# Hybrid transformer stack: attention, state-space scan, gated convolution, three feed-forward layers

A Trainium2 kernel in raw Bass, and a series of changes to it. Each change is traced through the code, then its result is given.

SP streams weight panels into four `raw` slots; ACT copies each panel into a float32r high part, DVE makes the low remainder, and PE adds three products per block in PSUM banks that DVE and ACT drain. The attention stage runs two `Fori` loops of four trips, each trip handling eight units of scores, exponentials, transposes and value products. Beside it, Pool sums eight 768-column modulation slices in the single buffer `ada_acc`, PE spreads each slice into `bank[7]`, and DVE copies it into `mod`. Order between engines comes from hand-counted semaphores, most of them one count per kind of event; Pool, ACT and DVE each have a `Chain` besides, for dependences inside that engine.

## The inputs

The reference program's inputs, by name, type and shape:

~~~text
x: float32 [1, 512, 1024]
norm_gains: float32 [2, 4, 1024]
nsa_w_in: float32 [1, 1024, 2608]
nsa_cmp_pos: float32 [1, 2, 32, 64]
nsa_cmp_w1: float32 [1, 2, 2048, 256]
nsa_cmp_w2: float32 [1, 2, 256, 64]
nsa_w_out: float32 [1, 1024, 1024]
ssd_w_in: float32 [1, 1024, 5152]
ssd_conv_w: float32 [1, 4, 3072]
ssd_conv_b: float32 [1, 3072]
ssd_dt_bias: float32 [1, 32]
ssd_a_log: float32 [1, 32]
ssd_d: float32 [1, 32]
ssd_norm_w: float32 [1, 2048]
ssd_w_out: float32 [1, 2048, 1024]
ffn_w_up: float32 [2, 1024, 5632]
ffn_conv_w: float32 [2, 3, 5632]
ffn_conv_b: float32 [2, 5632]
ffn_w_down: float32 [2, 2816, 1024]
c_2: float32 [1, 1024]
ada_w_2: float32 [1, 1024, 6144]
ada_b_2: float32 [1, 6144]
norm_gains_2: float32 [1, 4, 1024]
conv_w_in_2: float32 [1, 1024, 3072]
conv_w_2: float32 [1, 3, 1024]
conv_w_out_2: float32 [1, 1024, 1024]
attn_w_qkv_2: float32 [0, 1024, 3072]
attn_rel_bias_2: float32 [0, 16, 513]
attn_w_out_2: float32 [0, 1024, 1024]
ffn_w_gate_up_2: float32 [1, 1024, 5632]
ffn_w_down_2: float32 [1, 2816, 1024]
~~~

## The kernel

This version passes the check below. Parts that the changes do not touch are left out, as marked.

~~~python
from contextlib import ExitStack
import numpy as np
import concourse.bass as bass
from concourse import mybir
F32 = mybir.dt.float32
F32R = mybir.dt.float32r
ALU = mybir.AluOpType
ACT = mybir.ActivationFunctionType
AX = mybir.AxisListType
P = 128
S = 512
NT = S // P
D = 1024
KD = D // P
FH = 2816
KF = FH // P
HALF_F = KF // 2
HD = 64
NQ = 8
NC = (S - 32) // 16 + 1
SH = 32
CH = 24
NZ = 16
EPS = 1e-6
NEG = -1e30
QSCALE = HD ** -0.5
ADA_SLICE = 768
ADA_SLICES = 6 * D // ADA_SLICE
PHASES = [
# ... lines 30 to 33 left out
START, COUNT, BLOCKS, PER_TILE, DRAM_AT = {}, {}, {}, {}, {}
PANEL_BLOCKS = []
# ... lines 36 to 45 left out
TOTAL = len(PANEL_BLOCKS)
N8, N11 = _at8, _at11
OPERANDS = [("NSA_IN", 8), ("NSA_OUT", 8), ("UP1", 8), ("DOWN1", KF), ("SSD_IN", 8), ("SSD_OUT", NZ),
            ("UP2", 8), ("DOWN2", KF), ("CONV_IN", 8), ("CONV_OUT", 8), ("UP3", 8), ("DOWN3", KF)]
XT = {}
# ... lines 51 to 54 left out
EV, MV = {}, {}
# ... lines 56 to 65 left out
PARAMS = [("gains", 64), ("gains2", 32), ("ssd_w", CH * 4), ("ssd_b", CH), ("ffn_w", 2 * 44 * 3), ("ffn_b", 2 * 44),
          ("dskip", NZ), ("norm_w", NZ), ("c", KD), ("ada_b", 48), ("pos", 32), ("w2", 256), ("cw", 8 * 3)]
COL = {}
# ... lines 69 to 72 left out
NPAR = _n
class Chain:
    def __init__(self, eng, sem):
        self.eng, self.sem, self.n, self.off = eng, sem, 0, 0
    def __call__(self, ins):
        ins.then_inc(self.sem, 1)
        self.n += 1
        return self.n + self.off
    def wait(self, value=None):
        self.eng.wait_ge(self.sem, self.n + self.off if value is None else value)
def static(i):
    return isinstance(i, int)
def walk(eng, n, step, chain=None, per=0):
# ... lines 86 to 117 left out
def build(nc, w8, w11, xT, params, heads, w_cmp, w_ada, out, stop=None):
    with ExitStack() as ctx:
        def sem(name):
            return ctx.enter_context(nc.semaphore(name))
# ... lines 122 to 134 left out
        RAWW = HALF_F * P
# ... lines 136 to 144 left out
        par = sb("par", [P, NPAR])
        hpar = sb("hpar", [SH, 4])
        small = sb("small", [P, 32])
        csil = sb("csil", [P, KD])
# ... lines 149 to 153 left out
        def at(kb):
            return arena + int(kb * 1024)
# ... lines 156 to 160 left out
        UP = 516
# ... lines 162 to 181 left out
        mcmp = sb("mcmp", [P, NT, NC], F32, at(113))
        stat = sb("stat", [P, 2, 32], F32, at(113.75))
        ada_acc = sb("ada_acc", [P, ADA_SLICE], F32, at(114))
        ada_w = sb("ada_w", [P, 2, ADA_SLICE], F32, at(117))
# ... lines 186 to 189 left out
        ylo = sb("ylo", [P, NZ, S], F32R, at(16))
        xdt = sb("xdt", [P, SH, HD], F32, at(0))
        xdec = sb("xdec", [P, SH, HD], F32, at(8))
        state = sb("state", [P, SH, HD], F32, at(16))
        btok = sb("btok", [P, 4, P], F32, at(24))
        ebuf = sb("ebuf", [P, 2, S], F32, at(26))
        usum = sb("usum", [P, P], F32, at(30))
        smask = sb("smask", [P, P], F32, at(30.5))
        cbuf = sb("cbuf", [P, P], F32, at(31))
        xbuf = sb("xbuf", [P, 2, S], F32, at(112))
        spad = sb("spad", [P, UP], F32, at(116))
        cacc = sb("cacc", [P, 2, S], F32, at(118.25))
        dtt = sb("dtt", [SH, 2, S], F32, at(122.25))
        dtk = sb("dtk", [P, NT, 2, SH], F32, at(126.25))
        acs = sb("acs", [P, 3, SH], F32, at(127.25))
        dw = sb("dw", [SH, 5, S], F32, at(0))
        cc = sb("cc", [P, KD, S], F32, at(32))
        cy = sb("cy", [P, KD, S], F32, at(48))
        yc_hi = sb("yc_hi", [P, KD, S], F32R, at(64))
        yc_lo = sb("yc_lo", [P, KD, S], F32R, at(80))
        m_conv = sb("m_conv", [P, KD, S], F32, at(96))
        cpad = sb("cpad", [P, UP], F32, at(112))
        cyt = sb("cyt", [P, 2, S], F32, at(115))
        bank = [ctx.enter_context(nc.psum_tensor(f"bank{k}", [P, 512], F32)) for k in range(8)]
        stat_ps, bc_ps = bank[5], bank[4]
        s_raw = [sem(f"raw_landed{k}") for k in range(4)]
        s_in = sem("inputs_landed")
        s_const = sem("constants_made")
        s_carry = [sem(f"waits_taken_{e}") for e in ("sp", "dve", "pool")]
        s_hi = sem("weight_hi_made")
        s_lo = sem("weight_lo_made")
        s_pe = sem("panels_multiplied")
        s_ev = sem("in_tiles_taken")
        s_m = sem("out_tiles_taken")
        s_xh = sem("operand_hi_made")
        s_xt = sem("operand_lo_made")
        s_h = sem("residual_updated")
        s_sa = sem("squares_made")
# ... lines 228 to 251 left out
        s_S = sem("scores_made")
        s_sc = sem("scores_masked")
        s_nb = sem("negative_max_made")
        s_e = sem("exps_made")
        s_P = sem("probs_scaled")
        s_T = sem("probs_turned")
        s_tv = sem("turned_kept_dve")
        s_ta = sem("turned_kept_act")
        s_pv = sem("pv_made")
        s_ada_w = [sem(f"ada_w_landed{k}") for k in range(2)]
        s_ada = sem("ada_slices_summed")
        s_adap = sem("ada_slices_spread")
        s_mod = sem("ada_slices_kept")
        s_csil = sem("c_silu")
        s_cacc = sem("conv_sums_made")
        s_cv = sem("conv_silu_made")
        s_dt = sem("dt_steps")
        s_dta = sem("dt_act_steps")
        s_dtp = sem("dt_turned")
        s_dtk = sem("dt_kept")
        s_xtp = sem("x_turned")
        s_xd = sem("x_dt_made")
        s_bt = sem("b_kept")
        s_ac = sem("cumsums_made")
        s_acv = sem("cumsums_kept")
        s_dec = sem("decays_made")
        s_xdec = sem("x_decayed")
        s_cb = sem("cb_made")
        s_cbk = sem("cb_kept")
        s_lb = sem("cumsums_spread")
        s_ein = sem("segments_made")
        s_ee = sem("segment_exps")
        s_xe = sem("spread_exps")
# ... lines 285 to 291 left out
        def col(name, k=0, rows=P):
            c = COL[name] + k
            return par[0:rows, c:c + 1]
        block = ctx.enter_context(nc.Block())
        def psum_ap(t):
            return bank[t][:, :]
        @block.sync
        def _(sp):
            sp.dma_start(h[:, 0:4, :], xT[:, 0:4, :]).then_inc(s_in, 16)
            sp.dma_start(h[:, 4:8, :], xT[:, 4:8, :]).then_inc(s_in, 16)
            sp.dma_start(par[:, :], params).then_inc(s_in, 16)
            sp.dma_start(hpar[:, 0:2], heads).then_inc(s_in, 16)
            def load(name, c, i):
                g = START[name] + c
                nb = BLOCKS[name]
                if g >= 4 or not static(i):
                    sp.wait_ge(s_raw[g % 4], 16 * (g // 4) + 16 * i)
                    if not static(i):
                        sp.sem_inc(s_carry[0], 1)
                    sp.wait_ge(s_lo, g - 3 + 4 * i)
                    if not static(i):
                        sp.sem_inc(s_carry[0], 1)
                src = (w8 if nb == 8 else w11)[DRAM_AT[name] + c + 4 * i]
                sp.dma_start(raw[g % 4][:, 0:nb * P], src).then_inc(s_raw[g % 4], 16)
            for name, n, _, _ in PHASES:
                walk(sp, n, lambda c, i: load(name, c, i))
            sp.wait_ge(s_out, 16 * 8)
        @block.gpsimd
        def _(pool):
# ... lines 321 to 350 left out
            def ada_load(k, s):
                pool.dma_start(ada_w[:, k % 2, :], w_ada[s, k]).then_inc(s_ada_w[k % 2], 16)
# ... lines 353 to 355 left out
            with pool.Fori(0, ADA_SLICES) as s:
                chain.off = s * per
                chain.wait()
                ada_load(0, s)
                ada_load(1, s)
                for k in range(KD):
                    pool.wait_ge(s_ada_w[k % 2], 16 * (k // 2 + 1) + 16 * (KD // 2) * s)
                    if k == 0:
                        pool.wait_ge(s_adap, s)
                    pool.sem_inc(s_carry[2], 1)
                    if k == 0:
                        done = chain(pool.tensor_scalar(ada_acc[:, :], ada_w[:, 0, :], csil[:, 0:1], 1.0,
                                                        ALU.mult, ALU.mult))
                    else:
                        chain(pool.tensor_scalar(ada_w[:, k % 2, :], ada_w[:, k % 2, :], csil[:, k:k + 1], 1.0,
                                                 ALU.mult, ALU.mult))
                        chain.wait()
                        ins = pool.tensor_tensor(ada_acc[:, :], ada_acc[:, :], ada_w[:, k % 2, :], ALU.add)
                        if k < KD - 1:
                            done = chain(ins)
                        else:
                            ins.then_inc(s_ada, 1)
                            pool.wait_ge(s_ada, s + 1)
                            pool.sem_inc(s_carry[2], 1)
                            chain(pool.memset(small[:, 31:32], 0.0))
                    if k + 2 < KD:
                        pool.wait_ge(s_pool, done)
                        ada_load(k + 2, s)
            assert chain.n - before == per, (chain.n - before, per)
            chain.n = before + per * ADA_SLICES
            chain.off = 0
            add_squares(KD)
            add_squares(KD)
            pool.wait_ge(s_pe, START["SSD_IN"] + 41)
            chain(pool.memset(usum[:, :], 1.0))
# ... lines 391 to 398 left out
            for c in range(NT):
                tok = slice(c * P, (c + 1) * P)
                if c < NT - 1:
# ... lines 402 to 405 left out
                    for k in range(4):
                        hs = slice(8 * k, 8 * k + 8)
                        pool.tensor_tensor(xdec[:, hs, :], xdt[:, hs, :],
                                           acs[:, 1, hs].unsqueeze(2).to_broadcast([P, 8, HD]),
                                           ALU.mult).then_inc(s_xdec, 1)
                if c > 0:
# ... lines 412 to 423 left out
        def _(pe):
            def stats_a(q):
                pe.wait_ge(s_sq, q + 1)
                if q:
                    pe.wait_ge(s_ms, q)
                for t in range(NT):
                    mm = pe.matmul(stat_ps[:, t:t + 1], ssum[:, t * P:(t + 1) * P], ones[:, 0:1],
                                   start=True, stop=True)
                mm.then_inc(s_stat, 1)
            def stats_b(q):
                pe.wait_ge(s_diag, q + 1)
                if q:
                    pe.wait_ge(s_rb, q)
                pe.matmul(bc_ps[:, :], ones[:, :], tmp[:, 0, :], start=True, stop=True).then_inc(s_bc, 1)
            def gemm(name, hi, lo, taken, taken_at, q=None, panels=None, others=()):
# ... lines 439 to 443 left out
                def weights(c, i):
                    pe.wait_ge(s_lo, st + c + 1 + 4 * i)
                def bank_free(c, i):
                    t = c // per
                    if not static(i) or t >= nbank:
                        pe.wait_ge(taken, taken_at + t - nbank + 1 + (4 // per) * i)
                def block_of(c, kb, bk):
                    w = (st + c) % 2
                    k = kb + nb * (c % per)
                    first, last = k == 0, k == nb * per - 1
                    cols = slice(kb * P, (kb + 1) * P)
                    pe.matmul(bk, whi[w][:, cols], hi[:, k, :], start=first, stop=False)
                    pe.matmul(bk, whi[w][:, cols], lo[:, k, :], start=False, stop=False)
                    return pe.matmul(bk, wlo[w][:, cols], hi[:, k, :], start=False, stop=last)
                def step(c, i):
                    bk = psum_ap((c // per) % nbank)
                    if c in (0, 1) and static(i) and per == 1:
                        if c == 0:
                            weights(1, 0)
                            for kb in range(nb):
                                pe.wait_ge(s_xt, XT[name] + kb + 1)
                                for cc_ in (0, 1):
                                    mm = block_of(cc_, kb, psum_ap(cc_))
                                    if kb == nb - 1:
                                        mm.then_inc(s_pe, 1)
                            if q is not None:
                                stats_a(q)
                        return
# ... lines 472 to 474 left out
                    for kb in range(nb):
                        if static(i) and c < per:
                            pe.wait_ge(s_xt, XT[name] + kb + nb * c + 1)
                        mm = block_of(c, kb, bk)
                    mm.then_inc(s_pe, 1)
                    if static(i) and c == 2 and q is not None:
                        stats_b(q)
                walk(pe, n, step)
# ... lines 483 to 529 left out
            for j in range(2):
                with pe.Fori(4 * j, 4 * j + 4) as t:
                    def scores(u):
                        qt, a = u // 2, u % 2
                        rows = slice(a * HD, (a + 1) * HD)
                        n = (qt + 1) * P
                        q_ = qst[rows, qt * P:(qt + 1) * P]
                        pe.wait_ge(s_sc, u + 8 * t)
                        pe.matmul(bank[0][:, 0:n], q_, qkv[rows, 12 + j, 0:n], start=True, stop=True)
                        pe.matmul(bank[1][:, 0:n], q_, qkv[rows, 14 + j, 0:n], start=True, stop=True)
                        pe.matmul(bank[2][:, 0:NC], q_, kct[rows, j, :], start=True, stop=True).then_inc(s_S, 1)
                    def turn(u):
                        qt = u // 2
                        pe.wait_ge(s_P, 1 + u + 8 * t)
                        pe.wait_ge(s_tv, u + 8 * t)
                        pe.wait_ge(s_ta, u + 8 * t)
                        for r in range(2):
                            for kb in range(qt + 1):
                                ks = slice(kb * P, (kb + 1) * P)
                                pe.transpose(bank[3 + r][:, ks], pbuf[:, u % 2, r, ks], ident[:, :])
                        pe.transpose(bank[5][0:NC, 0:P], pcmp[:, u % 2, 0:NC], ident[:, :]).then_inc(s_T, 1)
                    def pv(u):
                        qt, a = u // 2, u % 2
                        o = bank[6][a * HD:(a + 1) * HD, qt * P:(qt + 1) * P]
                        pe.wait_ge(s_tv, 1 + u + 8 * t)
                        pe.wait_ge(s_ta, 1 + u + 8 * t)
                        if u == 0:
                            pe.wait_ge(s_xt, XT["NSA_OUT"] + t)
                        g = 2 * j + a
                        for r in range(2):
                            for kb in range(qt + 1):
                                pe.matmul(o, vtok[:, kb, r * 256 + g * HD:r * 256 + (g + 1) * HD],
                                          pt[:, u % 2, r, kb * P:(kb + 1) * P], start=r == 0 and kb == 0, stop=False,
                                          skip_group_check=True)
                        pe.matmul(o, vct[:, g, :], ptc[:, u % 2, :], start=False, stop=True,
                                  skip_group_check=True).then_inc(s_pv, 1)
# ... lines 566 to 569 left out
                            scores(u + 1)
                        turn(u)
                        if u:
                            pv(u - 1)
                    pv(7)
                    pe.wait_ge(s_ada, 1 + t)
                    pe.wait_ge(s_mod, t)
                    for f in range(ADA_SLICE // P):
                        mm = pe.matmul(bank[7][:, f:f + 1], ada_acc[:, f * P:(f + 1) * P], ones[:, 0:1],
                                       start=True, stop=True)
                    mm.then_inc(s_adap, 1)
            outs = [(s_ev, EV["UP1"]), (s_sc, 64), (s_tv, 64), (s_ta, 64)]
            gemm("NSA_OUT", xhi, xlo, s_m, MV["NSA_OUT"], others=outs)
            stats_a(Q_NSA_POST)
# ... lines 584 to 591 left out
            for t in range(NT):
                for r in range(2):
                    mm = pe.transpose(bank[5][:, (2 * t + r) * SH:(2 * t + r + 1) * SH],
                                      dtt[:, r, t * P:(t + 1) * P], ident[0:SH, 0:SH])
            mm.then_inc(s_dtp, 1)
            pe.wait_ge(s_const, 2)
            pe.wait_ge(s_cv, 40)
            pe.wait_ge(s_ev, EV["UP2"])
            for c in range(NT):
# ... lines 601 to 617 left out
                dta = dtk[:, c, 1, :]
                pe.matmul(bank[5][:, 0:SH], usum[:, :], dta, start=True, stop=True)
                pe.matmul(bank[5][:, SH:2 * SH], ones[:, :], dta, start=True, stop=True).then_inc(s_ac, 1)
                pe.wait_ge(s_xd, 4 * (c + 1))
                for g in range(4):
                    G = 4 * c + g
# ... lines 624 to 627 left out
                    for v in range(2):
                        U = 2 * G + v
# ... lines 630 to 642 left out
                    for v in range(2):
                        U = 2 * G + v
# ... lines 645 to 689 left out
        def _(act):
            chain = Chain(act, s_act)
            def weight_hi(g, i):
                if g >= TOTAL:
                    return
                n = PANEL_BLOCKS[g] * P
                act.wait_ge(s_raw[g % 4], 16 * (g // 4 + 1) + 16 * i)
                if g >= 2:
                    act.wait_ge(s_pe, g - 1 + 4 * i)
                act.activation(whi[g % 2][:, 0:n], raw[g % 4][:, 0:n], ACT.Copy).then_inc(s_hi, 1)
            def stats_root(q):
                act.wait_ge(s_ms, q + 1)
                act.activation(root, ms, ACT.Sqrt).then_inc(s_sqrt, 1)
            def stats_keep(q):
                act.wait_ge(s_bc, q + 1)
                act.activation(rstd_b[:, :], bc_ps[:, :], ACT.Copy).then_inc(s_rb, 1)
            added = [0]
            def square(src, j, n):
                need = added[0] + (max(1, j - 2) if j >= 2 else 0)
                if need:
                    act.wait_ge(s_pa, need)
                act.activation(sqr[:, j % 2, :], src, ACT.Square).then_inc(s_sa, 1)
                if j == n - 1:
                    added[0] += n - 1
            def project_in(name, post, q=None, panels=None):
                st = START[name]
                def step(c, i):
                    weight_hi(st + c + 2, i)
                    if q is not None and static(i) and c == 0:
                        stats_root(q)
                        return
                    if q is not None and static(i) and c == 1:
                        stats_keep(q)
                        post(0, 0)
                    post(c, i)
# ... lines 725 to 727 left out
                def step(c, i):
                    weight_hi(st + c + 2, i)
                    if c % per == per - 1:
                        t = c // per
                        act.wait_ge(s_pe, st + c + 1 + 4 * i)
                        act.activation(m[:, t + (4 // per) * i, :], psum_ap(t % (4 if per == 1 else 2)), ACT.Copy)\
                            .then_inc(s_m, 1)
                walk(act, COUNT[name], step)
            def operands(name, gain, updated):
                for j in range(KD):
                    if updated is not None:
                        act.wait_ge(s_h, updated + j + 1)
                    act.activation(xhi[:, j, :], h[:, j, :], ACT.Copy, scale=gain(j)).then_inc(s_xh, 1)
                    square(h[:, j, :], j, KD)
            def ffn_post(gates_before, hidden_before):
                def post(c, i):
                    t = c // 2 + 2 * i
                    if c % 2 == 0:
                        act.wait_ge(s_cg, gates_before + t + 1)
                        act.activation(sg[:, :], tmp[:, 0, :], ACT.Silu).then_inc(s_sg, 1)
                    else:
                        act.wait_ge(s_hid, hidden_before + t + 1)
                        act.activation(hid_hi[:, c // 2 + 2 * i, :], hid[:, :], ACT.Copy).then_inc(s_xh, 1)
# ... lines 751 to 780 left out
            for j in range(2):
                with act.Fori(4 * j, 4 * j + 4) as t:
                    def exps(u):
# ... lines 784 to 791 left out
                        act.activation(pcmp[:, b, 0:NC], pcmp[:, b, 0:NC], ACT.Exp, scale=QSCALE,
                                       bias=stat[:, b, 6:7], accum_out=stat[:, b, 10:11]).then_inc(s_e, 1)
                    def keep(u):
                        n = (u // 2 + 1) * P
                        act.wait_ge(s_T, 1 + u + 8 * t)
                        if u >= 2:
                            act.wait_ge(s_pv, u - 1 + 8 * t)
                        act.activation(ptc[:, u % 2, :], bank[5][0:NC, 0:P], ACT.Copy)
                        act.activation(pt[:, u % 2, 1, 0:n], bank[4][:, 0:n], ACT.Copy).then_inc(s_ta, 1)
                    exps(0)
                    for u in range(8):
# ... lines 803 to 816 left out
            def ssd_post(c, i):
                if c < 40:
                    act.wait_ge(s_cacc, c + 1 + 4 * i)
                    act.activation(ssd_dst(c, i), cacc[:, c % 2, :], ACT.Silu).then_inc(s_cv, 1)
            st = START["SSD_IN"]
            zone = {"z": False}
            def ssd_dst(c, i):
                return zb[:, c - 24 + 4 * i, :] if zone["z"] else cv[:, c + 4 * i, :]
            def ssd_step(c, i):
                weight_hi(st + c + 2, i)
                if static(i) and c == 0:
                    stats_root(Q_SSD_PRE)
                    return
                if static(i) and c == 1:
                    stats_keep(Q_SSD_PRE)
                    ssd_post(0, 0)
                ssd_post(c, i)
# ... lines 834 to 841 left out
            for c in range(NT):
# ... lines 843 to 849 left out
                if c:
                    act.wait_ge(s_stk, 4 * c)
                act.activation(acs[:, 1:3, :], acs[:, 1:3, :], ACT.Exp).then_inc(s_dec, 1)
                for g in range(4):
                    G = 4 * c + g
# ... lines 855 to 858 left out
                    for v in range(2):
                        U = 2 * G + v
# ... lines 861 to 867 left out
            def group_squares(g):
                act.wait_ge(s_yk, 12 + g + 1)
                for j in range(4):
                    square(zb[:, 4 * g + j, :], j, 4)
# ... lines 872 to 900 left out
            def conv_post(c, i):
                if c >= 16:
                    act.wait_ge(s_hid, 2 * KF + NZ + KD + c - 16 + 1)
                    act.activation(yc_hi[:, c - 16, :], cyt[:, c % 2, :], ACT.Copy).then_inc(s_xh, 1)
# ... lines 905 to 913 left out
            def up3_post(c, i):
                if c % 2 == 0:
                    act.wait_ge(s_pe, START["UP3"] + c + 1 + 4 * i)
                    if not static(i) or c >= 2:
                        act.wait_ge(s_hid, base_t + c // 2 + 2 * i)
                    act.activation(sg[:, :], psum_ap(c % 4), ACT.Silu).then_inc(s_sg, 1)
                else:
                    act.wait_ge(s_hid, base_t + c // 2 + 1 + 2 * i)
                    act.activation(hid_hi[:, c // 2 + 2 * i, :], hid[:, :], ACT.Copy).then_inc(s_xh, 1)
# ... lines 923 to 931 left out
        def _(dve):
            chain = Chain(dve, s_dve)
            def weight_lo(g, i):
                if g >= TOTAL:
                    return
                n = PANEL_BLOCKS[g] * P
                dve.wait_ge(s_hi, g + 1 + 4 * i)
                dve.tensor_tensor(wlo[g % 2][:, 0:n], raw[g % 4][:, 0:n], whi[g % 2][:, 0:n].bitcast(F32),
                                  ALU.subtract).then_inc(s_lo, 1)
            def stats(q, width):
                dve.wait_ge(s_stat, q + 1)
                dve.tensor_scalar(ms, stat_ps[:, 0:4], 1.0 / width, EPS, ALU.mult, ALU.add).then_inc(s_ms, 1)
                dve.wait_ge(s_sqrt, q + 1)
                chain(dve.reciprocal(rt, root))
                chain.wait()
                dve.tensor_tensor(tmp[:, 0, :].rearrange("p (a b) -> p a b", a=NT),
                                  ident[:, :].unsqueeze(1).to_broadcast([P, NT, P]),
                                  rt.unsqueeze(2).to_broadcast([P, NT, P]), ALU.mult).then_inc(s_diag, 1)
            def operand_lo(name, j, gain):
                dve.wait_ge(s_xh, XT[name] + j + 1)
                dve.scalar_tensor_tensor(out=xlo[:, j, :], in0=h[:, j, :], scalar=gain(j),
                                         in1=xhi[:, j, :].bitcast(F32), op0=ALU.mult, op1=ALU.subtract)\
                    .then_inc(s_xt, 1)
            def update(q, m, post_gain, name=None, pre_gain=None):
                dve.wait_ge(s_rb, q + 1)
# ... lines 957 to 987 left out
            def ffn_up(name, layer, xt_at, tile_at, q):
                st, ev = START[name], EV[name]
                def lo_of(c, i):
                    dve.wait_ge(s_xh, xt_at + c // 2 + 1 + 2 * i)
                    dve.tensor_tensor(hid_lo[:, c // 2 + 2 * i, :], hid[:, :],
                                      hid_hi[:, c // 2 + 2 * i, :].bitcast(F32), ALU.subtract).then_inc(s_xt, 1)
                def step(c, i):
                    weight_lo(st + c + 2, i)
# ... lines 996 to 1009 left out
                    def wc(tap):
                        return par[:, bass.ds(COL["ffn_w"] + 3 * k + tap, 1)]
# ... lines 1012 to 1039 left out
            def nsa_take(c, i):
                dve.wait_ge(s_pe, c + 1 + 4 * i)
                if static(i) and c == 16:
                    dve.tensor_tensor(gt[:, :], bank[0][0:48, :], rstd_b[0:48, :], ALU.mult).then_inc(s_ev, 1)
                else:
                    dve.tensor_tensor(qkv[:, c + 4 * i, :], psum_ap(c % 4), rstd_b[:, :], ALU.mult)\
                        .then_inc(s_ev, 1)
            def nsa_step(c, i):
                weight_lo(START["NSA_IN"] + c + 2, i)
                if static(i) and c == 0:
                    stats(Q_NSA_PRE, D)
                    return
                if static(i) and c == 1:
                    dve.wait_ge(s_rb, 1)
                    nsa_take(0, 0)
                if static(i) and c > 16:
                    return
                nsa_take(c, i)
# ... lines 1058 to 1086 left out
            for j in range(2):
                before, per = chain.n, 8 * 3 + 2
                with dve.Fori(4 * j, 4 * j + 4) as t:
                    chain.off = (t - 4 * j) * per
                    def masked(u):
                        qt, b = u // 2, u % 2
                        n = (qt + 1) * P
                        dve.wait_ge(s_S, 1 + u + 8 * t)
                        if u >= 2:
                            dve.wait_ge(s_T, u - 1 + 8 * t)
                        dve.sem_inc(s_carry[1], 1)
                        for r in range(2):
                            dve.tensor_tensor_reduce(pbuf[:, b, r, 0:n], bank[r][:, 0:n], mbig[:, S - n:S], 1.0,
                                                     -3e38, ALU.add, ALU.max, stat[:, b, r:r + 1])
                        dve.tensor_tensor_reduce(pcmp[:, b, 0:NC], bank[2][:, 0:NC], mcmp[:, qt, :], 1.0,
                                                 -3e38, ALU.add, ALU.max, stat[:, b, 2:3]).then_inc(s_sc, 1)
                        dve.wait_ge(s_sc, 1 + u + 8 * t)
                        dve.tensor_scalar(stat[:, b, 4:7], stat[:, b, 0:3], -QSCALE, None, ALU.mult)\
                            .then_inc(s_nb, 1)
                    def scaled(u):
                        qt, b = u // 2, u % 2
                        n = (qt + 1) * P
                        dve.wait_ge(s_e, 3 + 3 * u + 24 * t)
                        chain(dve.reciprocal(stat[:, b, 12:15], stat[:, b, 8:11]))
                        hd = (8 * j + 4 * b) - 4 * j
                        gsel = gtok[:, qt, bass.ds(3 * hd + 3 * t + 1, 2)]
                        gcmp = gtok[:, qt, bass.ds(3 * hd + 3 * t, 1)]
                        chain.wait()
                        dve.tensor_tensor(stat[:, b, 16:18], stat[:, b, 12:14], gsel, ALU.mult)
                        if qt == 0:
                            chain(dve.scalar_tensor_tensor(out=stat[:, b, 18:19], in0=stat[:, b, 14:15],
                                                           scalar=rowok[:, 0:1], in1=gcmp,
                                                           op0=ALU.mult, op1=ALU.mult))
                        else:
                            chain(dve.tensor_tensor(stat[:, b, 18:19], stat[:, b, 14:15], gcmp, ALU.mult))
                        chain.wait()
                        chain(dve.tensor_scalar(pcmp[:, b, 0:NC], pcmp[:, b, 0:NC], stat[:, b, 18:19], None,
                                                ALU.mult))
                        dve.tensor_scalar(pbuf[:, b, 0, 0:n], pbuf[:, b, 0, 0:n], stat[:, b, 16:17], None, ALU.mult)
                        dve.tensor_scalar(pbuf[:, b, 1, 0:n], pbuf[:, b, 1, 0:n], stat[:, b, 17:18], None,
                                          ALU.mult).then_inc(s_P, 1)
                    def keep(u):
                        n = (u // 2 + 1) * P
                        dve.wait_ge(s_T, 1 + u + 8 * t)
                        if u >= 2:
                            dve.wait_ge(s_pv, u - 1 + 8 * t)
                        dve.tensor_copy(pt[:, u % 2, 0, 0:n], bank[3][:, 0:n]).then_inc(s_tv, 1)
                    dve.tensor_copy(qst[:, :], qkv[:, t, :]).then_inc(s_qst, 1)
                    masked(0)
# ... lines 1136 to 1141 left out
                    keep(7)
                    dve.wait_ge(s_xh, XT["NSA_OUT"] + 1 + t)
                    chain(dve.tensor_tensor(xlo[:, t, :], bank[6][:, :], xhi[:, t, :].bitcast(F32), ALU.subtract))
                    dve.wait_ge(s_adap, 1 + t)
                    chain(dve.tensor_copy(mod[:, bass.ds(6 * t, 6)], bank[7][:, 0:6]))
                    chain.wait()
                    dve.tensor_copy(stat[:, 0, 30:31], stat[:, 0, 16:17]).then_inc(s_mod, 1)
                    dve.tensor_copy(stat[:, 0, 31:32], stat[:, 0, 16:17]).then_inc(s_xt, 1)
                assert chain.n - before == per, (chain.n - before, per)
                chain.n, chain.off = before + 4 * per, 0
            chain(dve.tensor_tensor(mod[:, :], mod[:, :], par[:, COL["ada_b"]:COL["ada_b"] + 48], ALU.add))
            chain.wait()
            g2 = par[:, COL["gains2"]:COL["gains2"] + 32].rearrange("p (a k) -> p a k", a=4)
# ... lines 1155 to 1165 left out
            chain.wait()
            ffn_up("UP1", 0, XT["DOWN1"], 0, Q_F1_PRE)
            project_out("DOWN1", m_x)
            stats(Q_F1_POST, D)
# ... lines 1170 to 1174 left out
            def ssd_take(c, i):
                dve.wait_ge(s_pe, st + c + 1 + 4 * i)
                if c == 40:
                    dve.tensor_tensor(dw[:, 0, :], bank[0][0:SH, :], rstd_b[0:SH, :], ALU.mult).then_inc(s_ev, 1)
                    return
                if not static(i) or c >= 2:
                    dve.wait_ge(s_cv, c - 1 + 4 * i)
                if zone["z"]:
                    ins = dve.tensor_tensor(cacc[:, c % 2, :], psum_ap(c % 4), rstd_b[:, :], ALU.mult)
                    chain(ins)
                    chain.wait()
                    dve.tensor_copy(small[:, 30:31], rt[:, 0:1]).then_inc(s_ev, 1)
                    dve.tensor_copy(small[:, 29:30], rt[:, 0:1]).then_inc(s_cacc, 1)
                    return
                dve.wait_ge(s_cacc, c + 4 * i)
                dve.tensor_tensor(spad[:, 3:3 + S], psum_ap(c % 4), rstd_b[:, :], ALU.mult).then_inc(s_ev, 1)
                dve.wait_ge(s_ev, ev + c + 1 + 4 * i)
                k = c + 4 * i
                for tap in (3, 2, 1, 0):
                    w = par[:, bass.ds(COL["ssd_w"] + 4 * k + tap, 1)]
                    if tap == 3:
# ... lines 1196 to 1203 left out
                    else:
                        ins.then_inc(s_cacc, 1)
            def ssd_step(c, i):
                weight_lo(st + c + 2, i)
                if static(i) and c == 0:
                    stats(Q_SSD_PRE, D)
                    return
                if static(i) and c == 1:
                    dve.wait_ge(s_rb, Q_SSD_PRE + 1)
                    ssd_take(0, 0)
                ssd_take(c, i)
# ... lines 1215 to 1241 left out
            dve.wait_ge(s_dtp, 1)
            dve.tensor_copy(dtk[:, :, :, :].rearrange("p t r h -> p (t r h)"), bank[5][:, 0:NT * 2 * SH])\
                .then_inc(s_dtk, 1)
            dve.wait_ge(s_dtk, 1)
            dve.wait_ge(s_cv, 40)
            dve.wait_ge(s_const, 2)
            for c in range(NT):
# ... lines 1249 to 1263 left out
                chain.wait()
                dve.tensor_tensor(acs[:, 1, :], acs[:, 2, :], acs[:, 0, :], ALU.subtract).then_inc(s_acv, 1)
                dve.wait_ge(s_dec, c + 1)
                def segments(g, v):
                    U = 8 * c + 2 * g + v
# ... lines 1269 to 1271 left out
                    for k in range(4):
                        hd = 8 * g + 4 * v + k
                        ins = dve.scalar_tensor_tensor(
                            out=ebuf[:, v, k * P:(k + 1) * P], in0=bank[v][:, k * P:(k + 1) * P],
                            scalar=acs[:, 0, hd:hd + 1], in1=smask[:, :], op0=ALU.subtract, op1=ALU.add)
                    ins.then_inc(s_ein, 1)
                def weights(g, v):
                    U = 8 * c + 2 * g + v
                    dve.wait_ge(s_ee, U + 1)
                    dve.wait_ge(s_cbk, 4 * c + g + 1)
                    dve.tensor_tensor(ebuf[:, v, :].rearrange("p (a l) -> p a l", a=4),
                                      ebuf[:, v, :].rearrange("p (a l) -> p a l", a=4),
                                      cbuf[:, :].unsqueeze(1).to_broadcast([P, 4, P]), ALU.mult).then_inc(s_w, 1)
                for g in range(4):
                    G = 4 * c + g
# ... lines 1287 to 1299 left out
                    if c < NT - 1:
# ... lines 1301 to 1305 left out
                        else:
                            chain(dve.tensor_tensor(state[:, hs, :], state[:, hs, :],
                                                    acs[:, 2, hs].unsqueeze(2).to_broadcast([P, 8, HD]), ALU.mult))
                            chain.wait()
                            dve.tensor_tensor(state[:, hs, :], state[:, hs, :], pr, ALU.add).then_inc(s_stk, 1)
            for g in range(4):
# ... lines 1312 to 1316 left out
                for j in range(4 * g, 4 * g + 4):
                    dve.wait_ge(s_xh, XT["SSD_OUT"] + j + 1)
                    dve.tensor_tensor(ylo[:, j, :], zb[:, j, :], yhi[:, j, :].bitcast(F32), ALU.subtract)\
                        .then_inc(s_xt, 1)
            project_out("SSD_OUT", m_x)
            stats(Q_SSD_POST, D)
            update(Q_SSD_POST, m_x, lambda j: col("gains", 40 + j), "UP2", lambda j: col("gains", 48 + j))
            chain(dve.memset(upad[:, :, 0:2], 0.0))
            chain.wait()
            ffn_up("UP2", 1, XT["DOWN2"], KF, Q_F2_PRE)
            project_out("DOWN2", m_x)
            stats(Q_F2_POST, D)
            update(Q_F2_POST, m_x, lambda j: col("gains", 56 + j))
            def modulated(q, f, name):
                stats(q, D)
                dve.wait_ge(s_rb, q + 1)
                def low(j):
                    dve.wait_ge(s_xh, XT[name] + j + 1)
                    dve.scalar_tensor_tensor(out=xlo[:, j, :], in0=tmp[:, j % 2, :],
                                             scalar=mod[:, 24 * f + j:24 * f + j + 1],
                                             in1=xhi[:, j, :].bitcast(F32), op0=ALU.add, op1=ALU.subtract)\
                        .then_inc(s_xt, 1)
                for j in range(KD):
                    if j >= 2:
                        dve.wait_ge(s_xt, XT[name] + j - 1)
                    dve.scalar_tensor_tensor(out=tmp[:, j % 2, :], in0=h[:, j, :], scalar=gmod[:, 2 * f, j:j + 1],
                                             in1=rstd_b[:, :], op0=ALU.mult, op1=ALU.mult).then_inc(s_hid, 1)
                    if j:
                        low(j - 1)
                low(KD - 1)
            modulated(Q_CONV_PRE, 0, "CONV_IN")
# ... lines 1348 to 1350 left out
            def conv_low(t):
                dve.wait_ge(s_xh, XT["CONV_OUT"] + t + 1)
                dve.tensor_tensor(yc_lo[:, t, :], cyt[:, t % 2, :], yc_hi[:, t, :].bitcast(F32), ALU.subtract)\
                    .then_inc(s_xt, 1)
            for c in range(24):
                weight_lo(st + c + 2, 0)
                dve.wait_ge(s_pe, st + c + 1)
                t = c % 8
                if c < 8:
                    dve.tensor_copy(cc[:, t, :], psum_ap(c % 4)).then_inc(s_ev, 1)
                elif c < 16:
                    dve.wait_ge(s_ev, ev + 8)
                    chain.wait()
                    dve.tensor_tensor(cpad[:, 2:2 + S], psum_ap(c % 4), cc[:, t, :], ALU.mult).then_inc(s_ev, 1)
                    dve.wait_ge(s_ev, ev + c + 1)
                    chain(dve.tensor_scalar(cy[:, t, :], cpad[:, 2:2 + S], col("cw", 3 * t + 2), None, ALU.mult))
                    for tap in (1, 0):
                        chain.wait()
                        chain(dve.scalar_tensor_tensor(out=cy[:, t, :], in0=cpad[:, tap:tap + S],
                                                       scalar=col("cw", 3 * t + tap), in1=cy[:, t, :],
                                                       op0=ALU.mult, op1=ALU.add))
                else:
                    chain.wait()
                    if t >= 2:
                        dve.wait_ge(s_xt, XT["CONV_OUT"] + t - 1)
                    chain(dve.tensor_tensor(cyt[:, t % 2, :], psum_ap(c % 4), cy[:, t, :], ALU.mult))
                    chain.wait()
                    dve.tensor_copy(small[:, 28:29], rt[:, 0:1]).then_inc(s_ev, 1)
                    dve.tensor_copy(small[:, 27:28], rt[:, 0:1]).then_inc(s_hid, 1)
                    if t:
                        conv_low(t - 1)
            conv_low(7)
            project_out("CONV_OUT", m_conv)
            stats(Q_CONV_POST, D)
            update(Q_CONV_POST, m_conv, lambda j: gmod[:, 1, j:j + 1])
            modulated(Q_F3_PRE, 1, "UP3")
            st, ev = START["UP3"], EV["UP3"]
            def low3(c, i):
                t = c // 2 + 2 * i
                dve.wait_ge(s_xh, XT["DOWN3"] + 1 + t)
                dve.tensor_tensor(hid_lo[:, t, :], hid[:, :], hid_hi[:, t, :].bitcast(F32), ALU.subtract)\
                    .then_inc(s_xt, 1)
            def step3(c, i):
                weight_lo(st + c + 2, i)
                if c % 2 == 0:
                    if not static(i) or c:
                        low3(c - 2, i)
                    dve.wait_ge(s_sg, 2 * KF + c // 2 + 1 + 2 * i)
                    dve.tensor_copy(small[:, 28:29], rt[:, 0:1]).then_inc(s_ev, 1)
                else:
                    dve.wait_ge(s_pe, st + c + 1 + 4 * i)
                    dve.wait_ge(s_xt, XT["DOWN3"] + c // 2 + 2 * i)
                    chain(dve.tensor_tensor(hid[:, :], psum_ap(c % 4), sg[:, :], ALU.mult))
                    chain.wait()
                    dve.tensor_copy(small[:, 28:29], rt[:, 0:1]).then_inc(s_ev, 1)
                    dve.tensor_copy(small[:, 27:28], rt[:, 0:1]).then_inc(s_hid, 1)
            walk(dve, 44, step3, chain, 2)
            low3(42, 0)
            project_out("DOWN3", m_x)
            stats(Q_F3_POST, D)
            update(Q_F3_POST, m_x, lambda j: gmod[:, 3, j:j + 1])
def pack(inputs):
    v = {k: np.asarray(a) for k, a in inputs.items()}
    def panels(w):
        k, f = w.shape
        return w.reshape(k // P, P, f // P, P).transpose(2, 1, 0, 3).reshape(f // P, P, k)
    def halves(w):
        k, f = w.shape
        w = w.reshape(2, k // 2 // P, P, f // P, P).transpose(3, 0, 2, 1, 4)
        return w.reshape(2 * f // P, P, k // 2)
    def paired(a, b):
        return np.stack([panels(a), panels(b)], 1).reshape(2 * a.shape[1] // P, P, a.shape[0])
# ... lines 1423 to 1444 left out
    def cols(a):
        return a.reshape(-1, P).T
    def taps(a, tiles):
        return a.reshape(a.shape[0], tiles, P).transpose(2, 1, 0).reshape(P, -1)
    def pair_cols(a):
        return np.stack([a[..., FH:].reshape(-1, KF, P), a[..., :FH].reshape(-1, KF, P)], 2).reshape(-1, 2 * FH)
# ... lines 1451 to 1465 left out
def kernel(**inputs):
# ... lines 1467 to 1470 left out
    for name, a in pack(inputs).items():
        arrays[name] = np.ascontiguousarray(a)
        args.append(nc.dram_tensor(name, arrays[name].shape, F32, kind="ExternalInput").ap())
    out = nc.dram_tensor("out_t", (P, KD, S), F32, kind="ExternalOutput").ap()
# ... lines 1475 to 1478 left out
~~~

## The check

Each version is built for the chip and then run in the instruction-level simulator with its race detector on. The run must end, and the outputs must be finite and agree with the reference within bounds. A version can fail by a data race (a PSUM bank conflict among them), a semaphore race, a deadlock, NaN or inf, wrong values, a read of memory that it has not written, or a refusal by the build. The simulator fills memory that was never written with NaN and refuses most reads of bytes that still belong to an earlier tile.

## Change 1, to the kernel above

~~~diff
--- before.py
+++ after.py
@@ -360,8 +360,6 @@
                 ada_load(1, s)
                 for k in range(KD):
                     pool.wait_ge(s_ada_w[k % 2], 16 * (k // 2 + 1) + 16 * (KD // 2) * s)
-                    if k == 0:
-                        pool.wait_ge(s_adap, s)
                     pool.sem_inc(s_carry[2], 1)
                     if k == 0:
                         done = chain(pool.tensor_scalar(ada_acc[:, :], ada_w[:, 0, :], csil[:, 0:1], 1.0,
~~~

The change removes the Pool engine's wait on `s_adap` before the first product of each `ada_acc` slice. Two things are to be checked: whether the PE matmuls into `bank[7]` have read one slice of `ada_acc` before Pool's `k == 0` write starts the next, and whether the PE wait on `s_ada` at `1 + t` admits only the finished sum of slice `t`.

Pool rewrites `ada_acc` from scratch at `k == 0` of each of 8 slices (6144 / 768), then adds seven products; the last add increments `s_ada`. PE reads the buffer with six matmuls, the last of which increments `s_adap`. The deleted wait asked at slice `s` for `s_adap` at `s`, so slice 1 waited for slice 0 to be read. The waits printed in the loop now are on `s_ada_w`, on `s_ada`, on `s_pool` and on the chain, all raised by Pool's own instructions or its DMAs. After slice 0, Pool goes straight on into the same 768 columns.

PE's trip 0 goes through its attention units to `pv(7)` before it reaches `pe.wait_ge(s_ada, 1 + t)`, which asks for 1. That is a lower bound: counts 2 and 3 satisfy it equally. It orders the matmuls behind slice 0's final add and behind nothing later. Pool's adds for later slices therefore have no order against PE's read of `ada_acc`, and `bank[7]` can receive another slice's partial sums.

Verdict: it fails with a data race.

Result: the version failed with a data race.

~~~text
RaceCondition: Single-core race (core 0)
READ(ada_acc_98) without proper synchronization with prior op WRITE(ada_acc_98) which is Pool instruction #177, but this READ is only synchronized with Pool instructions through #47.
Prior Instruction I-1181 :  PL TensorTensor wait:S[pool_chain]>=R[Pool_tmp_1178] out=[dt.float32@ada_acc_98_set:[[768, 128], [1, 768]]] in=[dt.float32@ada_acc_98_set:[[768, 128], [1, 768]], dt.float32@ada_w_99_set:[[1536, 128], [1, 768]]] op=AluOpType.add  update:S[pool_chain]++1
Current Instruction I-2259 :  PE Matmult wait:S[ada_slices_kept]>=R[PE_PE___fori_2060_i_snap_2063] out=[dt.float32@bank7_set:[[512, 128], [1, 1]]] in=[dt.float32@ones_63_set:[[128, 128], [1, 1]], dt.float32@ada_acc_98_set:[[768, 128], [1, 128]]] start_tensor_calc=True stop_tensor_calc=True tile_size=(128, 128) tile_position=(0, 0) 
~~~

## Change 2, to the kernel above

~~~diff
--- before.py
+++ after.py
@@ -306,11 +306,7 @@
                 nb = BLOCKS[name]
                 if g >= 4 or not static(i):
                     sp.wait_ge(s_raw[g % 4], 16 * (g // 4) + 16 * i)
-                    if not static(i):
-                        sp.sem_inc(s_carry[0], 1)
                     sp.wait_ge(s_lo, g - 3 + 4 * i)
-                    if not static(i):
-                        sp.sem_inc(s_carry[0], 1)
                 src = (w8 if nb == 8 else w11)[DRAM_AT[name] + c + 4 * i]
                 sp.dma_start(raw[g % 4][:, 0:nb * P], src).then_inc(s_raw[g % 4], 16)
             for name, n, _, _ in PHASES:
@@ -360,8 +356,6 @@
                 ada_load(1, s)
                 for k in range(KD):
                     pool.wait_ge(s_ada_w[k % 2], 16 * (k // 2 + 1) + 16 * (KD // 2) * s)
-                    if k == 0:
-                        pool.wait_ge(s_adap, s)
                     pool.sem_inc(s_carry[2], 1)
                     if k == 0:
                         done = chain(pool.tensor_scalar(ada_acc[:, :], ada_w[:, 0, :], csil[:, 0:1], 1.0,
@@ -381,6 +375,7 @@
                     if k + 2 < KD:
                         pool.wait_ge(s_pool, done)
                         ada_load(k + 2, s)
+                pool.wait_ge(s_adap, s + 1)
             assert chain.n - before == per, (chain.n - before, per)
             chain.n = before + per * ADA_SLICES
             chain.off = 0
@@ -534,15 +529,17 @@
                         rows = slice(a * HD, (a + 1) * HD)
                         n = (qt + 1) * P
                         q_ = qst[rows, qt * P:(qt + 1) * P]
-                        pe.wait_ge(s_sc, u + 8 * t)
+                        if u:
+                            pe.wait_ge(s_sc, u + 8 * t)
                         pe.matmul(bank[0][:, 0:n], q_, qkv[rows, 12 + j, 0:n], start=True, stop=True)
                         pe.matmul(bank[1][:, 0:n], q_, qkv[rows, 14 + j, 0:n], start=True, stop=True)
                         pe.matmul(bank[2][:, 0:NC], q_, kct[rows, j, :], start=True, stop=True).then_inc(s_S, 1)
                     def turn(u):
                         qt = u // 2
                         pe.wait_ge(s_P, 1 + u + 8 * t)
-                        pe.wait_ge(s_tv, u + 8 * t)
-                        pe.wait_ge(s_ta, u + 8 * t)
+                        if u:
+                            pe.wait_ge(s_tv, u + 8 * t)
+                            pe.wait_ge(s_ta, u + 8 * t)
                         for r in range(2):
                             for kb in range(qt + 1):
                                 ks = slice(kb * P, (kb + 1) * P)
@@ -573,7 +570,6 @@
                             pv(u - 1)
                     pv(7)
                     pe.wait_ge(s_ada, 1 + t)
-                    pe.wait_ge(s_mod, t)
                     for f in range(ADA_SLICE // P):
                         mm = pe.matmul(bank[7][:, f:f + 1], ada_acc[:, f * P:(f + 1) * P], ones[:, 0:1],
                                        start=True, stop=True)
@@ -1145,7 +1141,6 @@
                     dve.wait_ge(s_adap, 1 + t)
                     chain(dve.tensor_copy(mod[:, bass.ds(6 * t, 6)], bank[7][:, 0:6]))
                     chain.wait()
-                    dve.tensor_copy(stat[:, 0, 30:31], stat[:, 0, 16:17]).then_inc(s_mod, 1)
                     dve.tensor_copy(stat[:, 0, 31:32], stat[:, 0, 16:17]).then_inc(s_xt, 1)
                 assert chain.n - before == per, (chain.n - before, per)
                 chain.n, chain.off = before + 4 * per, 0
~~~

The change moves Pool's `s_adap` wait to the loop's end, removes the `s_mod` handshake, skips the PE waits at `u == 0` and drops the `sem_inc` calls in `load`. Two things are to be checked: whether DVE has copied `bank[7]` into `mod` before PE's next slice overwrites it, and whether `scores(0)` and `turn(0)` write their banks only after the previous iteration's readers finish.

DVE's trip `t` copies `bank[7][:, 0:6]` into `mod` under `chain`, passes `chain.wait()`, and only then issues the copy that increments `s_xt`. PE's `pv(0)` waits for `s_xt` at `XT["NSA_OUT"] + t`; in the next trip that value includes this increment. The `bank[7]` matmuls stand after `pv(7)` of that trip, so the copy is over. Pool's closing wait asks for `s + 1`, so the next `k == 0` write follows PE's read, and PE's eight increments satisfy slice 7.

`turn(0)` writes banks 3 to 5, which both `keep(7)` calls of the trip before read. That trip's `pv(7)` waited for `s_tv` and `s_ta` at 1 + 7 + 8(t − 1) = 8t, the value now skipped. Banks 0 to 2 are read by `masked(7)`, which holds DVE for `s_sc` at 8t. `turn(7)` waited for `s_P` at 8t, raised by DVE on probabilities made from those scores, so `scores(0)` follows the reads. In trip 0 the skipped values are 0. Both waits in `load` remain ahead of `sp.dma_start`.

Verdict: it passes the check.

Result: the version passed the check.

## Change 3, to the kernel above

~~~diff
--- before.py
+++ after.py
@@ -261,7 +261,6 @@
         s_ada_w = [sem(f"ada_w_landed{k}") for k in range(2)]
         s_ada = sem("ada_slices_summed")
         s_adap = sem("ada_slices_spread")
-        s_mod = sem("ada_slices_kept")
         s_csil = sem("c_silu")
         s_cacc = sem("conv_sums_made")
         s_cv = sem("conv_silu_made")
@@ -360,8 +359,6 @@
                 ada_load(1, s)
                 for k in range(KD):
                     pool.wait_ge(s_ada_w[k % 2], 16 * (k // 2 + 1) + 16 * (KD // 2) * s)
-                    if k == 0:
-                        pool.wait_ge(s_adap, s)
                     pool.sem_inc(s_carry[2], 1)
                     if k == 0:
                         done = chain(pool.tensor_scalar(ada_acc[:, :], ada_w[:, 0, :], csil[:, 0:1], 1.0,
@@ -381,6 +378,7 @@
                     if k + 2 < KD:
                         pool.wait_ge(s_pool, done)
                         ada_load(k + 2, s)
+                pool.wait_ge(s_adap, s + 1)
             assert chain.n - before == per, (chain.n - before, per)
             chain.n = before + per * ADA_SLICES
             chain.off = 0
@@ -573,7 +571,6 @@
                             pv(u - 1)
                     pv(7)
                     pe.wait_ge(s_ada, 1 + t)
-                    pe.wait_ge(s_mod, t)
                     for f in range(ADA_SLICE // P):
                         mm = pe.matmul(bank[7][:, f:f + 1], ada_acc[:, f * P:(f + 1) * P], ones[:, 0:1],
                                        start=True, stop=True)
@@ -1145,7 +1142,6 @@
                     dve.wait_ge(s_adap, 1 + t)
                     chain(dve.tensor_copy(mod[:, bass.ds(6 * t, 6)], bank[7][:, 0:6]))
                     chain.wait()
-                    dve.tensor_copy(stat[:, 0, 30:31], stat[:, 0, 16:17]).then_inc(s_mod, 1)
                     dve.tensor_copy(stat[:, 0, 31:32], stat[:, 0, 16:17]).then_inc(s_xt, 1)
                 assert chain.n - before == per, (chain.n - before, per)
                 chain.n, chain.off = before + 4 * per, 0
~~~

The change moves Pool's `s_adap` wait from the first product to the end of each iteration and removes `s_mod` with its PE wait and DVE increment. Two things are to be checked: whether PE has read `ada_acc` before Pool's next iteration overwrites it, and whether DVE has copied `bank[7]` into `mod` before PE's matmuls for the next slice write that bank.

Pool's iteration `s` now ends with `pool.wait_ge(s_adap, s + 1)`, and the next write to `ada_acc` is the `k == 0` product of slice `s + 1`. PE raises `s_adap` once per trip, on the last of six matmuls that read the 768 columns in pieces of 128. The Trainium skill's page "TensorE: Matmul & The Clock Gate" states that matmuls complete in program order, so the count covers all six reads. Iteration 7 asks for 8. PE's trip 7 supplies the eighth after `s_ada` reaches 8, which Pool raises before this wait, so no circle forms.

DVE's trip `t` copies `bank[7][:, 0:6]` into `mod`, passes `chain.wait()`, and then issues the remaining `stat` copy with `.then_inc(s_xt, 1)`. That increment therefore stands for a finished read of the bank. In PE's next trip, `pv(0)` waits for `s_xt` one higher than in trip `t`, which includes it, and the six matmuls into `bank[7]` come after `pv(7)` of that trip. The removed `s_mod` copy was outside `chain`, so `per` stays 8 * 3 + 2 = 26.

Verdict: it passes the check.

Result: the version passed the check.
